# A change to a kernel

A Trainium2 kernel in Tile. Each change is traced through the code before it is run; then its result is given, and at the end why.

## The inputs

From the reference program:

~~~python
D_MODEL = 2048
BATCH = 1
SEQ = 256
DEPTH = 2
HEAD_DIM = 128
GDN_HEADS = 8
ATT_HEADS = 8
GDN_WIDTH = GDN_HEADS * HEAD_DIM
ATT_WIDTH = ATT_HEADS * HEAD_DIM
MIX_WIDTH = GDN_WIDTH + ATT_WIDTH
GDN_CONV = 4
GDN_CHUNK = 64
KV_RANK = 256
IDX_HEADS = 16
IDX_DIM = 64
INDEX_TOPK = 256
Q_BLOCK = 128
ROPE_THETA = 10000.0
D_FF = 5632
FFN_CONV = 3
LN_EPS = 1e-5
RMS_EPS = 1e-6
DN_ALPHA = (2 * DEPTH) ** 0.25
DN_BETA = (8 * DEPTH) ** -0.25
PROJ_SIZES = (GDN_WIDTH, GDN_WIDTH, GDN_WIDTH, GDN_WIDTH, GDN_HEADS, GDN_HEADS,
              ATT_WIDTH, KV_RANK, IDX_HEADS * IDX_DIM, IDX_DIM, IDX_HEADS)
PROJ_WIDTH = sum(PROJ_SIZES)
kernel_name = "hymba_gdn_dsa_convffn_deepnorm"
_drawn_inputs = setup_inputs
def setup_inputs(seed: int = 0) -> dict:
    key = jax.random.key(seed)
    ks = jax.random.split(key, 20)
    L = DEPTH
    nrm = jax.random.normal
    dt = jnp.exp(jax.random.uniform(ks[4], (L, GDN_HEADS), minval=np.log(1e-3), maxval=np.log(1e-1)))
    return {
        "x": nrm(ks[0], (BATCH, SEQ, D_MODEL), jnp.float32),
        "w_in": nrm(ks[1], (L, D_MODEL, PROJ_WIDTH), jnp.float32) * D_MODEL ** -0.5,
        "gdn_conv_w": nrm(ks[2], (L, GDN_CONV, 3 * GDN_WIDTH), jnp.float32) * GDN_CONV ** -0.5,
        "gdn_a_log": jnp.log(jax.random.uniform(ks[3], (L, GDN_HEADS), minval=1.0, maxval=16.0)),
        "gdn_dt_bias": dt + jnp.log(-jnp.expm1(-dt)),
        "gdn_norm_w": 1.0 + 0.02 * nrm(ks[5], (L, HEAD_DIM), jnp.float32),
        "kv_norm_w": 1.0 + 0.02 * nrm(ks[6], (L, KV_RANK), jnp.float32),
        "w_ukv": nrm(ks[7], (L, KV_RANK, 2 * ATT_WIDTH), jnp.float32) * KV_RANK ** -0.5,
        "idx_k_norm_g": 1.0 + 0.02 * nrm(ks[8], (L, IDX_DIM), jnp.float32),
        "idx_k_norm_b": 0.02 * nrm(ks[9], (L, IDX_DIM), jnp.float32),
        "w_out": nrm(ks[10], (L, MIX_WIDTH, D_MODEL), jnp.float32) * (MIX_WIDTH ** -0.5 * DN_BETA),
        "ln1_g": 1.0 + 0.02 * nrm(ks[11], (L, D_MODEL), jnp.float32),
        "ln1_b": 0.02 * nrm(ks[12], (L, D_MODEL), jnp.float32),
        "ffn_up": nrm(ks[13], (L, D_MODEL, 2 * D_FF), jnp.float32) * D_MODEL ** -0.5,
        "ffn_conv_w": nrm(ks[14], (L, FFN_CONV, 2 * D_FF), jnp.float32) * FFN_CONV ** -0.5,
        "ffn_conv_b": 0.02 * nrm(ks[15], (L, 2 * D_FF), jnp.float32),
        "ffn_down": nrm(ks[16], (L, D_FF, D_MODEL), jnp.float32) * (D_FF ** -0.5 * DN_BETA),
        "ln2_g": 1.0 + 0.02 * nrm(ks[17], (L, D_MODEL), jnp.float32),
        "ln2_b": 0.02 * nrm(ks[18], (L, D_MODEL), jnp.float32),
    }
def setup_inputs(seed=0):
    import zlib
    import numpy as np
    out = dict(_drawn_inputs(seed))
    spreads = {}
    factors = {'gdn_norm_w': 8.0,
     'kv_norm_w': 8.0,
     'idx_k_norm_g': 7.604,
     'idx_k_norm_b': 7.776,
     'ffn_conv_b': 6.125}
    for name, (base, spread) in spreads.items():
        noise = np.random.default_rng([zlib.crc32(name.encode()), seed]).standard_normal(out[name].shape)
        drawn = base * np.exp(spread * noise) if base else spread * noise
        out[name] = __import__('jax').numpy.asarray(drawn.astype(out[name].dtype))
    for name, factor in factors.items():
        out[name] = (out[name] * factor).astype(out[name].dtype)
    return out
~~~

## The kernel

This version passes the check below. Parts that the changes do not touch are left out, as marked.

~~~python
import numpy as np
import concourse.bass as bass
import concourse.tile as tile
from concourse import mybir
F32 = mybir.dt.float32
F32R = mybir.dt.float32r
I32 = mybir.dt.int32
AF = mybir.ActivationFunctionType
ALU = mybir.AluOpType
AX = mybir.AxisListType
PSUM = bass.MemoryType.PSUM
DRAM = bass.MemoryType.DRAM
D = 2048
T = 256
P = 128
NH = 8
KT = D // P
DFF = 5632
FT = DFF // P
KC = 8
SUB = 8
RAW = 3
AHEAD = 2
ACC = 5
NSLOT = 33
GWAIT = 4
IWAIT = 4
IRATE = 2
IWAIT2 = 8
MWAIT = 3
YPD = 0
YPD2 = 0
YPL = 1
YPW = 0
YPG = 1
OA = 31
WARM0 = 10
ZB = 3
FOLD = 3
YPK = 1
YP5 = 0
YPC = 0
LNSUB = 6
WARM1 = 1
WARM2 = 1
LEAD = 6
LNQ = 2
LN_EPS = 1e-5
RMS_EPS = 1e-6
NEG = -1.0e30
MARK = -3.0e38
TOPK = 64
ROPE_THETA = 10000.0
PV = {}
_o = 0
for _n, _w in (("convw", 96), ("fcw", 264), ("fcb", 88), ("ln1g", 16), ("ln1b", 16), ("ln2g", 16),
               ("ln2b", 16), ("kvw", 2), ("gnw", 1), ("alog", 8), ("dtb", 8), ("ikg", 64), ("ikb", 64)):
    PV[_n] = (_o, _o + _w)
    _o += _w
NPV = _o
CST = {}
_o = 0
for _n, _w in (("ident", 128), ("tri", 128), ("dmask", 128), ("m32", 128), ("bd", 128), ("cmask", 384),
               ("cos", 256), ("sin", 256), ("icos", 256), ("isin", 256), ("tcos", 128), ("tsin", 128)):
    CST[_n] = (_o, _o + _w)
    _o += _w
NCST = _o
class Unit:
    def __init__(self, src, n, mm, pre=None, post=None, urgent=False):
        self.src, self.n, self.mm, self.pre, self.post, self.urgent = src, n, mm, pre, post, urgent
class Trunk:
    def __init__(self, nc, tc, a, depth, alpha, pools):
        self.nc, self.tc, self.a = nc, tc, a
        self.alpha = alpha
        self.depth = depth
        self.const, self.wp, self.sp, self.acc, self.mx, self.dr = pools
        self.units = []
        self.gens = []
        self.flags = set()
        self.pvt = {}
    def spawn(self, g):
        if next(g, self) is not self:
            self.gens.append(g)
    def step(self):
        for g in list(self.gens):
            if next(g, self) is self:
                self.gens.remove(g)
    def need(self, *names):
        n = 0
        while not all(x in self.flags for x in names):
            self.step()
            n += 1
            assert n < 1000, (names, self.flags)
    def drain(self):
        n = 0
        while self.gens:
            self.step()
            n += 1
            assert n < 1000
    def wait(self, *names):
        while not all(x in self.flags for x in names):
            yield
    def load(self, j):
        u = self.units[j]
        u.raw = self.wp.tile([P, KC * P], F32, tag="raw", name="raw", bufs=RAW)
        if j < KT // 2:
            self.nc.sync.dma_start(self.xT[:, 2 * j:2 * j + 2, :], self.a["xT"][:, 2 * j:2 * j + 2, :])
        elif j == KT // 2:
            self.load_pv(0)
        for o, e in self.pieces(j):
            self.nc.sync.dma_start(u.raw[:, o:e], u.src[:, o:e])
    def load_pv(self, l):
        self.pvt[l] = self.const.tile([P, NPV], F32, tag="pv", name="pv", bufs=1)
        self.nc.sync.dma_start(self.pvt[l], self.a["pv"][l])
    def pieces(self, j):
        n = self.units[j].n
        return ((0, n // 2), (n // 2, n)) if j == 0 else ((0, n),)
    def convert(self, j, after=None):
        nc = self.nc
        u = self.units[j]
        u.hi = self.wp.tile([P, KC * P], F32R, tag="hi", name="hi", bufs=AHEAD + 1)
        u.lo = self.wp.tile([P, KC * P], F32R, tag="lo", name="lo", bufs=AHEAD + 1)
        if after is not None:
            nc.vector.tensor_copy(u.hi[:, 0:1], after)
        for i, (o, e) in enumerate(self.pieces(j)):
            if j == 0:
                self.split(self.X[:, i, :], self.xT[:, i, :])
            nc.scalar.activation(u.hi[:, o:e], u.raw[:, o:e], AF.Copy)
            nc.vector.tensor_tensor(u.lo[:, o:e], u.raw[:, o:e], u.hi[:, o:e].bitcast(F32), op=ALU.subtract)
    def run(self):
        N = len(self.units)
        for j in range(min(RAW, N)):
            self.load(j)
        def ahead(j, after=None):
            if j < N:
                self.convert(j, after)
                if j + RAW < N:
                    self.load(j + RAW)
# ... lines 139 to 162 left out
    def mm3(self, acc, hi, lo, j, xs, first, last, fold=False):
        nc = self.nc
        if fold:
            for n, (w, o) in enumerate(((hi, 0), (hi, 256), (lo, 0))):
                nc.tensor.matmul(acc[:, 0:256], w[:, j * P:(j + 1) * P], xs[:, o:o + 256], start=first and n == 0,
                                 stop=last and n == 2)
            return
        nc.tensor.matmul(acc[:, 0:512], hi[:, j * P:(j + 1) * P], xs[:, 0:512], start=first, stop=last,
                         skip_group_check=True)
        nc.tensor.matmul(acc[:, 256:512], lo[:, j * P:(j + 1) * P], xs[:, 0:256], start=False, stop=last,
                         skip_group_check=True)
    def newacc(self):
        return self.acc.tile([P, 512], F32, tag="acc", name="acc")
    def group(self, src, xs, nk, pre, done, nf=4):
        kk = KC // nf
        accs = []
        def unit(c):
            def mm(hi, lo):
                if c == 0:
                    accs.extend(self.newacc() for _ in range(nf))
                for q in range(kk):
                    k = c * kk + q
                    for f in range(nf):
                        self.mm3(accs[f], hi, lo, q * nf + f, xs(k), k == 0, k == nk - 1)
                    yield
            def post():
                for f in range(nf):
                    done(f, accs[f])
            return Unit(src[:, c * KC * P:(c + 1) * KC * P], KC * P, mm, lambda: pre(c),
                        post if c == nk // kk - 1 else None)
        self.units.extend(unit(c) for c in range(nk // kk))
    def single(self, src, xs, nk, done, pre=None, urgent=False, fold=False):
        box = {}
        def unit(c0, n):
            def mm(hi, lo):
                if c0 == 0:
                    box["acc"] = self.newacc()
                for q in range(n):
                    if fold and urgent and c0 + n == nk and q == LNQ:
                        self.st = [self.bank("st"), self.bank("st")]
                        for st in self.st:
                            self.nc.tensor.matmul(st[:, 0:2], self.ones, self.zero, start=True, stop=False,
                                                  skip_group_check=True)
                    self.mm3(box["acc"], hi, lo, q, xs(c0 + q), c0 + q == 0, c0 + q == nk - 1, fold)
                    if q % SUB == SUB - 1 or q == n - 1:
                        yield
# ... lines 209 to 211 left out
    def t256(self, tag, bufs=2, dt=F32):
        return self.sp.tile([P, 256], dt, tag=tag, name=tag, bufs=bufs)
    def m256(self, name):
        return self.mp.tile([P, 256], F32, tag="m256", name=name, bufs=NSLOT)
    def m512(self, name):
        return self.mp.tile([P, 512], F32, tag="m512", name=name, bufs=3)
    def bank(self, name):
        return self.mx.tile([P, 512], F32, tag="mx", name=name)
    def move(self, dst, src, bit, scale=None):
        nc = self.nc
        if OA & bit:
            nc.scalar.activation(dst, src, AF.Copy, scale=1.0 if scale is None else scale)
        elif scale is None:
            nc.vector.tensor_copy(dst, src)
        else:
            nc.vector.tensor_scalar(dst, src, scale, None, op0=ALU.mult)
    def evac(self, acc, u):
        nc = self.nc
        c = self.t256("c", 4)
        nc.scalar.activation(c, acc[:, 256:512], AF.Copy)
        yield
        nc.vector.tensor_tensor(u, acc[:, 0:256], c, op=ALU.add)
        return u
    def rsqrt(self, y, x, n):
        for _ in self.rsqrt_steps(y, x, n):
            pass
    def rsqrt_steps(self, y, x, n):
        V = self.nc.vector
        t = self.sp.tile([P, 16], I32, tag="rs_t", name="rs_t", bufs=3)[:, 0:n]
        q = self.sp.tile([P, 16], F32, tag="rs_q", name="rs_q", bufs=3)[:, 0:n]
        V.tensor_scalar(t, x.bitcast(I32), 1, None, op0=ALU.logical_shift_right)
        V.tensor_scalar(y.bitcast(I32), t, -1.0, float(0x5F3759DF), op0=ALU.mult, op1=ALU.add)
        for i in range(3):
            V.scalar_tensor_tensor(q, y, -0.5, y, op0=ALU.mult, op1=ALU.mult)
            V.tensor_tensor(q, q, x, op=ALU.mult)
            V.scalar_tensor_tensor(y, q, 1.5, y, op0=ALU.add, op1=ALU.mult)
            if i < 2:
                yield
    def small(self, tag, n=16, bufs=2, dt=F32):
        return self.sp.tile([P, n], dt, tag=tag, name=tag, bufs=bufs)
    def split(self, dst, src):
        nc = self.nc
        nc.scalar.activation(dst[:, 0:256], src, AF.Copy)
        nc.vector.tensor_tensor(dst[:, 256:512], src, dst[:, 0:256].bitcast(F32), op=ALU.subtract)
    def c(self, name):
        lo, hi = CST[name]
        return self.cst[:, lo:hi]
    def pv(self, l, name):
        lo, hi = PV[name]
        return self.pvt[l][:, lo:hi]
    def ln_begin(self, pool):
        self.flags -= {(n, m) for n in ("pre", "sum") for m in range(KT)}
        mix = pool is self.mp
        self.racc = (self.m512("racc") if mix else pool.tile([P, 512], F32, name="racc")).rearrange(
            "p (s t) -> p s t", s=2)
        self.cbc = self.m256("cbc") if mix else pool.tile([P, 256], F32, name="cbc")
        self.mean = self.t256("y", 2)
    def ln_tile(self, m, acc):
        nc = self.nc
        V = nc.vector
# ... lines 272 to 293 left out
        V.tensor_tensor(x, x, c, op=ALU.add)
# ... lines 295 to 300 left out
    def ln_sums(self, vals, stop):
        nc = self.nc
        for st, v in zip(self.st, vals):
            for b in range(2):
                nc.tensor.matmul(st[:, b:b + 1], v[:, b * P:(b + 1) * P], self.inv, start=False, stop=stop,
                                 skip_group_check=True)
    def spread(self, bc, cols):
        for j in range(2):
            self.nc.tensor.matmul(bc[:, j * P:(j + 1) * P], cols[:, j:j + 1].to_broadcast([P, P]), self.c("ident"),
                                  start=True, stop=True, skip_group_check=True)
        return bc
    def warm(self, col, n):
        if n:
            ps = self.newacc()
            for _ in range(n):
                self.nc.tensor.matmul(ps, col.to_broadcast([P, P]), self.cst[:, 0:512], start=True, stop=True)
    def ln_last(self, acc, last):
        nc = self.nc
        V = nc.vector
# ... lines 320 to 329 left out
        V.tensor_tensor(v2, mu, mu, op=ALU.mult)
# ... lines 331 to 343 left out
    def ln_center(self, k, out=False):
        x = self.xT[:, k, :]
        (self.nc.vector if out and k % 4 == 3 and k > LNSUB else self.nc.gpsimd).tensor_tensor(x, x, self.mean, op=ALU.subtract)
    def ln_apply(self, l, gname, bname, k, out):
        nc = self.nc
        V = nc.vector
# ... lines 350 to 368 left out
    def chain_bias(self, l, bname):
        for k in range(KT):
            x = self.xT[:, k, :]
            self.nc.gpsimd.tensor_scalar(x, x, 1.0, self.pv(l, bname)[:, k:k + 1], op0=ALU.mult, op1=ALU.add)
            yield
    def setup(self):
        nc, a = self.nc, self.a
        self.cst = self.const.tile([P, NCST], F32, name="cst")
        self.xT = self.const.tile([P, KT, 256], F32, name="xT")
        self.X = self.const.tile([P, KT, 512], F32R, name="X")
        self.ones = self.const.tile([P, P], F32, name="ones")
# ... lines 380 to 382 left out
        for _ in range(WARM0):
            nc.tensor.matmul(ps[:, 0:P], self.ones, self.ones, start=True, stop=True)
        self.inv = self.const.tile([P, 1], F32, name="inv")
        nc.vector.memset(self.inv, 1.0 / D)
        self.zero = self.const.tile([P, 2], F32, name="zero")
        nc.vector.memset(self.zero, 0.0)
    def conv(self, y, u, w, nt, bias=None):
        nc = self.nc
        last = w[:, nt - 1:nt]
        if bias is None:
            self.move(y, u, 16, last)
        else:
            nc.vector.tensor_scalar(y, u, last, bias, op0=ALU.mult, op1=ALU.add)
        for s in range(1, nt):
            nc.vector.scalar_tensor_tensor(y[:, s:256], u[:, 0:256 - s], w[:, nt - 1 - s:nt - s], y[:, s:256],
                                           op0=ALU.mult, op1=ALU.add)
    def conv_silu(self, l, j, acc, bit):
        nc = self.nc
        if FOLD & bit:
            u = acc[:, 0:256]
        else:
            u = yield from self.evac(acc, self.m256("u"))
        y = self.m256("y")
        self.conv(y, u, self.cwh[:, 4 * j:4 * j + 4], 4)
        yield
        th = self.m256("th")
        nc.scalar.activation(th, y, AF.Tanh)
        yield
        nc.vector.scalar_tensor_tensor(y, th, 1.0, y, op0=ALU.add, op1=ALU.mult)
        return y
    def layer_begin(self, l):
        nc = self.nc
        self.flags.clear()
        self.mpc = self.tc.tile_pool(name=f"mp{l}", bufs=1)
        self.mp = mp = self.mpc.__enter__()
        if l:
            self.load_pv(l)
        self.LT = mp.tile([P, 8, 2, P], F32, name="LT")
        self.kT, self.XB, self.YB, self.zs, self.w, self.S, self.av, self.ak = {}, {}, {}, {}, {}, {}, {}, {}
        self.Xc = mp.tile([P, 8, 2, 32], F32, name="Xc")
        self.Yc = mp.tile([P, 8, 2, 32], F32, name="Yc")
        self.ssk = mp.tile([P, 2, 8], F32, name="ssk")
        self.cL = mp.tile([P, 2, 8], F32, name="cL")
        self.nk = mp.tile([P, 2, 8], F32, name="nk")
        self.cwh = mp.tile([P, 96], F32, name="cwh")
        nc.vector.tensor_scalar(self.cwh, self.pv(l, "convw"), 0.5, None, op0=ALU.mult)
        self.gnwh = mp.tile([P, 1], F32, name="gnwh")
        nc.vector.tensor_scalar(self.gnwh, self.pv(l, "gnw"), 0.5, None, op0=ALU.mult)
        self.idx = mp.tile([P, 384], F32, name="idx")
        self.nidx = 0
    def chain_small(self, l, acc):
        nc = self.nc
        V = nc.vector
        tri, ident = self.c("tri"), self.c("ident")
        u = yield from self.evac(acc, self.m256("u"))
        yield
        pt = self.bank("pt")
        for b in range(2):
            nc.tensor.transpose(pt[:, b * P:(b + 1) * P], u[:, b * P:(b + 1) * P], ident)
        tok = self.tok = self.mp.tile([P, 2, P], F32, name="tok")
        nc.scalar.activation(tok, pt[:, 0:256].rearrange("p (b f) -> p b f", b=2), AF.Copy)
        yield
        av = self.small("av").rearrange("p (b h) -> p b h", b=2)
        V.tensor_tensor(av, tok[:, :, 64:72], self.pv(l, "dtb")[:, None, :].to_broadcast([P, 2, 8]), op=ALU.add)
        av = av.rearrange("p b h -> p (b h)")
        ea = self.small("ea", 8)
        nc.scalar.activation(ea, self.pv(l, "alog"), AF.Exp)
        thb = self.small("thb").rearrange("p (b h) -> p b h", b=2)
        nc.scalar.activation(thb, tok[:, :, 72:80], AF.Tanh, scale=0.5)
        mx0 = self.small("mx0")
        V.tensor_scalar(mx0, av, 0.0, None, op0=ALU.max)
# ... lines 454 to 457 left out
        self.widx = self.mp.tile([P, 2, 16], F32, name="widx")
        V.tensor_scalar(self.widx, tok[:, :, 80:96], 1.0 / 32, None, op0=ALU.mult)
        yield
        self.beta = self.mp.tile([P, 2, 8], F32, name="beta")
        V.tensor_scalar(self.beta, thb, 0.5, 0.5, op0=ALU.mult, op1=ALU.add)
        z = self.small("z")
        V.tensor_scalar(z, e, 2.0, None, op0=ALU.add)
        V.reciprocal(z, z)
        V.tensor_tensor(z, z, e, op=ALU.mult)
        z2 = self.small("z2")
        V.tensor_tensor(z2, z, z, op=ALU.mult)
# ... lines 469 to 474 left out
        V.scalar_tensor_tensor(s, s, 2.0, z, op0=ALU.add, op1=ALU.mult)
        V.tensor_tensor(s, s, mx0, op=ALU.add)
        g = self.mp.tile([P, 16], F32, name="g")
        V.scalar_tensor_tensor(g.rearrange("p (b h) -> p b h", b=2), s.rearrange("p (b h) -> p b h", b=2), -1.0,
                               ea[:, None, :].to_broadcast([P, 2, 8]), op0=ALU.mult, op1=ALU.mult)
        yield
        for _ in range(YPG):
            yield
        pg = self.bank("pg")
        nc.tensor.matmul(pg[0:16, 128:256], g, tri, start=True, stop=True, skip_group_check=True)
        nc.tensor.matmul(pg[:, 0:16], tri, g, start=True, stop=True, skip_group_check=True)
        nc.tensor.matmul(pg[:, 16:32], self.ones, g, start=True, stop=True, skip_group_check=True)
        gr = self.mp.tile([16, P], F32, name="gr")
        V.tensor_copy(gr, pg[0:16, 128:256])
        gd = self.dr.tile([16, P], F32, tag="gd", name="gd")
        nc.gpsimd.dma_start(gd, gr)
        G = self.E = self.mp.tile([P, 16, P], F32, name="G")
        nc.gpsimd.dma_start(G, gd[None, :, :].to_broadcast([P, 16, P]))
        gc = self.mp.tile([P, 32], F32, name="gc")
        V.tensor_copy(gc, pg[:, 0:32])
        ngc = self.mp.tile([P, 16], F32, name="ngc")
        V.tensor_scalar(ngc, gc[:, 0:16], -1.0, None, op0=ALU.mult)
        self.egl = self.mp.tile([P, 8], F32, name="egl")
        V.tensor_tensor(self.egl, gc[:, 16:24], gc[:, 0:8], op=ALU.subtract)
        nc.scalar.activation(self.egl, self.egl, AF.Exp)
        egc = self.mp.tile([P, 8], F32, name="egc")
        nc.scalar.activation(egc, gc[:, 8:16], AF.Exp)
        self.negc = self.mp.tile([P, 8], F32, name="negc")
# ... lines 503 to 505 left out
        for _ in range(GWAIT):
            yield
        self.eG = self.mp.tile([P, 8, P], F32, name="eG")
        nc.scalar.activation(self.eG, G[:, 8:16, :], AF.Exp)
        for q in range(4):
            for j in range(4 * q, 4 * q + 4):
                V.scalar_tensor_tensor(G[:, j, :], G[:, j, :], ngc[:, j:j + 1], self.c("dmask"), op0=ALU.add,
                                       op1=ALU.min)
            nc.scalar.activation(G[:, 4 * q:4 * q + 4, :], G[:, 4 * q:4 * q + 4, :], AF.Exp)
            yield
        self.flags.add("E")
    def chain_kidx(self, l):
        nc = self.nc
        V = nc.vector
        x = self.tok[:, :, 0:64]
        s = self.small("ks", 2)
        V.tensor_reduce(s, x, axis=AX.X, op=ALU.add)
        V.tensor_scalar(s, s, -1.0 / 64, None, op0=ALU.mult)
        d = self.mp.tile([P, 2, 64], F32, name="kd")
        V.tensor_tensor(d, x, s[:, :, None].to_broadcast([P, 2, 64]), op=ALU.add)
        q = self.mp.tile([P, 2, 64], F32, name="kq")
        V.tensor_tensor(q, d, d, op=ALU.mult)
        v = self.small("kv", 2)
        V.tensor_reduce(v, q, axis=AX.X, op=ALU.add)
        V.tensor_scalar(v, v, 1.0 / 64, LN_EPS, op0=ALU.mult, op1=ALU.add)
        kz = self.m512("kz").rearrange("p (w b f) -> p w b f", w=2, b=2)
        nc.gpsimd.memset(kz, 0.0)
        yield
        r = self.small("kr", 2)
        yield from self.rsqrt_steps(r, v, 2)
        yield
        V.tensor_tensor(d, d, r[:, :, None].to_broadcast([P, 2, 64]), op=ALU.mult)
        V.tensor_tensor(d, d, self.pv(l, "ikg")[:, None, :].to_broadcast([P, 2, 64]), op=ALU.mult)
        V.tensor_tensor(d, d, self.pv(l, "ikb")[:, None, :].to_broadcast([P, 2, 64]), op=ALU.add)
        yield
        tcos = self.c("tcos").rearrange("p (b d) -> p b d", b=2)
# ... lines 542 to 544 left out
        V.tensor_tensor(d, d, tcos, op=ALU.mult)
# ... lines 546 to 552 left out
        for _ in range(YPK):
            yield
        pk = self.bank("pk")
        for w in range(2):
            for b in range(2):
                j = 2 * w + b
                nc.tensor.transpose(pk[:, j * P:(j + 1) * P], kz[:, w, b, :], self.c("ident"))
        self.kix = self.mp.tile([P, 2, 256], F32, name="kix")
        nc.scalar.activation(self.kix, pk.rearrange("p (w s) -> p w s", w=2), AF.Copy)
        self.flags.add("kix")
    def chain_k(self, l, h, acc):
        nc = self.nc
        V = nc.vector
        kT = self.kT[h] = yield from self.conv_silu(l, 8 + h, acc, 8 if h >= 3 else 0)
        yield
        yield from self.wait("E")
        pm = self.bank("pm")
        for c in range(2):
            cs = slice(c * P, (c + 1) * P)
            nc.tensor.matmul(pm[:, c * P:(c + 1) * P], kT[:, cs], kT[:, cs], start=True, stop=True,
                             skip_group_check=True)
        ss = self.ssk[:, :, h]
        junk = self.mp.tile([P, P], F32, tag="junk", name="junk", bufs=1)
        for c in range(2):
            V.tensor_tensor_reduce(junk, pm[:, c * P:(c + 1) * P], self.c("ident"), 1.0, RMS_EPS, op0=ALU.mult,
                                   op1=ALU.add, accum_out=self.ssk[:, c, h:h + 1])
        rc = self.small("rc", 2)
        V.reciprocal(rc, ss)
        V.tensor_tensor(self.cL[:, :, h], rc, self.beta[:, :, h], op=ALU.mult)
        for c in range(2):
            V.scalar_tensor_tensor(self.LT[:, h, c, :], pm[:, c * P:(c + 1) * P], self.cL[:, c, h:h + 1],
                                   self.E[:, c * 8 + h, :], op0=ALU.mult, op1=ALU.mult)
        self.flags.add(("k", h))
    def chain_inverse(self, l):
        nc = self.nc
        V = nc.vector
        yield from self.wait(*[("k", h) for h in range(8)])
        d1 = self.dr.tile([16, P, 32], F32, tag="d1", name="d1")
        LT = self.LT.rearrange("p h c i -> p (h c) i")
        for b in range(4):
            s = slice(32 * b, 32 * b + 32)
            nc.gpsimd.dma_start(d1[:, s, :].rearrange("n j i -> j n i"), LT[s, :, s])
        BX = self.mp.tile([64, 2, 32, 32], F32, tag="mixB", name="BX")
        B, X = BX[:, 0], BX[:, 1]
        nc.gpsimd.dma_start(B, d1.rearrange("n (b j) i -> (n b) j i", b=4))
        nc.gpsimd.memset(X, 0.0)
        nc.gpsimd.memset(X.rearrange("p i j -> p (i j)")[:, 0:1024:33], 1.0)
        nkf = self.nk.rearrange("p c h -> p (c h)")
        skf = self.ssk.rearrange("p c h -> p (c h)")
        yield from self.rsqrt_steps(nkf, skf, 16)
        V.tensor_tensor(nkf, nkf, skf, op=ALU.mult)
        for _ in range(IWAIT):
            yield
        for j in range(31):
            n, m = 31 - j, j + 1
            w = self.m256("Wd")[0:64, 0:n * m].rearrange("p (n m) -> p n m", n=n)
            V.tensor_tensor(w, B[:, j, j + 1:32][:, :, None].to_broadcast([64, n, m]),
                            X[:, j:j + 1, 0:m].to_broadcast([64, n, m]), op=ALU.mult)
            V.tensor_tensor(X[:, j + 1:32, 0:m], X[:, j + 1:32, 0:m], w, op=ALU.subtract)
            if j % IRATE == IRATE - 1:
                yield
        V.tensor_copy(B, X.rearrange("p i j -> p j i"))
        d2 = self.dr.tile([16, P, 32], F32, tag="d2", name="d2")
        d3 = self.dr.tile([16, P, 32], F32, tag="d3", name="d3")
        nc.gpsimd.dma_start(d2.rearrange("n (b i) j -> (n b) i j", b=4), X)
        nc.gpsimd.dma_start(d3.rearrange("n (b j) i -> (n b) j i", b=4), B)
        nc.gpsimd.dma_start(self.Xc.rearrange("p h c i -> p (h c) i"), d2.rearrange("n p j -> p n j"))
        nc.gpsimd.dma_start(self.Yc.rearrange("p h c i -> p (h c) i"), d3.rearrange("n p j -> p n j"))
        self.mixB = self.mp.tile([P, 8, 256], F32, tag="mixB", name="mixB")
        for _ in range(IWAIT2):
            yield
        for h in range(8):
            self.spawn(self.chain_merge(l, h))
    def chain_merge(self, l, h):
        nc = self.nc
        V = nc.vector
        ident = self.c("ident")
        if h >= 2:
            yield from self.wait(("m", h - 2))
        LT, Xc, Yc = self.LT[:, h], self.Xc[:, h], self.Yc[:, h]
        XB = self.m256("XB").rearrange("p (c i) -> p c i", c=2)
        YB = self.YB[h] = self.m256("YB").rearrange("p (c i) -> p c i", c=2)
        cm = self.m256("cm").rearrange("p (c i) -> p c i", c=2)
        bd = self.c("bd").rearrange("p (b i) -> p b i", b=4)
        for c in range(2):
            for dst, src in ((YB, Yc), (XB, Xc)):
                nc.gpsimd.tensor_tensor(dst[:, c, :].rearrange("p (b i) -> p b i", b=4),
                                        src[:, c:c + 1, :].to_broadcast([P, 4, 32]), bd, op=ALU.mult)
        nc.gpsimd.tensor_tensor(cm, LT, self.c("m32")[:, None, :].to_broadcast([P, 2, P]), op=ALU.mult)
        for _ in range(MWAIT):
            yield
        def bank(name):
            return self.bank(name).rearrange("p (c n) -> p c n", c=2)
        us = self.mp.tile([P, 2, 64], F32, tag="us", name="us", bufs=2)
        p0 = bank("p0")
        for c in range(2):
            nc.tensor.matmul(p0[:, c, 0:32], cm[:, c, :], Xc[:, c, :], start=True, stop=True, skip_group_check=True)
        V.tensor_copy(us[:, :, 0:32], p0[:, :, 0:32])
        yield
        p1 = bank("p1")
        for c in range(2):
            nc.tensor.matmul(p1[:, c, 0:32], YB[:, c, :], us[:, c, 0:32], start=True, stop=True,
                             skip_group_check=True)
        for s in (32, 96):
            V.tensor_scalar(XB[s:s + 32, :, s - 32:s], p1[s:s + 32, :, 0:32], -1.0, None, op0=ALU.mult)
        yield
        p2 = bank("p2")
        for c in range(2):
            nc.tensor.transpose(p2[:, c, 0:P], XB[:, c, :], ident)
        y64 = self.m256("y64").rearrange("p (c i) -> p c i", c=2)
        nc.scalar.activation(y64, p2[:, :, 0:P], AF.Copy)
        p3 = bank("p3")
        for c in range(2):
            nc.tensor.matmul(p3[:, c, 0:64], LT[0:64, c, :], XB[0:64, c, 0:64], start=True, stop=True,
                             skip_group_check=True)
        us2 = self.mp.tile([P, 2, 64], F32, tag="us", name="us2", bufs=2)
        V.tensor_copy(us2[64:128], p3[64:128, :, 0:64])
        yield
        p4 = bank("p4")
        for c in range(2):
            nc.tensor.matmul(p4[:, c, 0:64], y64[64:128, c, :], us2[64:128, c, :], start=True, stop=True,
                             skip_group_check=True)
        V.tensor_scalar(XB[64:128, :, 0:64], p4[64:128, :, 0:64], -1.0, None, op0=ALU.mult)
        yield
        for _ in range(YP5):
            yield
        p5 = bank("p5")
        for c in range(2):
            nc.tensor.transpose(p5[:, c, 0:P], XB[:, c, :], ident)
        nc.scalar.activation(YB, p5[:, :, 0:P], AF.Copy)
        self.flags.add(("m", h))
    def chain_z(self, l, h, acc):
        nc = self.nc
        if FOLD & 1:
            u = acc[:, 0:256]
        else:
            u = yield from self.evac(acc, self.m256("u"))
            yield
        th = self.m256("th")
        nc.scalar.activation(th, u, AF.Tanh, scale=0.5)
        yield
        self.zs[h] = self.m256("zs")
        nc.vector.scalar_tensor_tensor(self.zs[h], th, 1.0, u, op0=ALU.add, op1=ALU.mult)
    def chain_v(self, l, h, acc):
        nc = self.nc
        V = nc.vector
# ... lines 699 to 703 left out
        for c in range(2):
            nc.tensor.transpose(pv[:, c * P:(c + 1) * P], vT[:, c * P:(c + 1) * P], self.c("ident"))
        nc.tensor.transpose(pv[:, 256:384], self.kT[h][:, 0:P], self.c("ident"))
        vp = self.m256("vp")
        for c in range(2):
            nc.scalar.activation(vp[:, c * P:(c + 1) * P], pv[:, c * P:(c + 1) * P], AF.Copy,
                                 scale=self.nk[:, c, h:h + 1])
        kd = self.mp.tile([P, P], F32, tag="kd0", name="kd0", bufs=2)
# ... lines 712 to 714 left out
        YB = self.YB[h]
# ... lines 716 to 722 left out
        S = self.S[h] = self.mp.tile([P, P], F32, tag="S", name="S", bufs=2)
# ... lines 724 to 730 left out
        for _ in range(YPW):
# ... lines 732 to 737 left out
    def chain_q(self, l, h, acc):
        nc = self.nc
        V = nc.vector
# ... lines 741 to 743 left out
        qd = self.mp.tile([P, P], F32, tag="qd", name="qd", bufs=2)
# ... lines 745 to 769 left out
        junk = self.mp.tile([P, P], F32, tag="junk", name="junk", bufs=1)
# ... lines 771 to 781 left out
            nc.tensor.transpose(pt[:, c * P:(c + 1) * P], yo[:, c * P:(c + 1) * P], self.c("ident"))
# ... lines 783 to 785 left out
    def rope(self, dst, u, cosn, sinn):
        nc = self.nc
        V = nc.vector
        t = self.m256("rt")
        sn = self.c(sinn)
        V.tensor_tensor(t[0:64], u[64:128], sn[64:128], op=ALU.mult)
        V.tensor_tensor(t[64:128], u[0:64], sn[0:64], op=ALU.mult)
        V.tensor_tensor(dst, u, self.c(cosn), op=ALU.mult)
        V.tensor_tensor(dst, dst, t, op=ALU.add)
    def chain_c0(self, l, acc):
        self.cu = [self.m256("cu0"), self.m256("cu1")]
        c = self.t256("c", 4)
        self.nc.scalar.activation(c, acc[:, 256:512], AF.Copy)
        self.nc.vector.tensor_tensor(self.cu[0], acc[:, 0:256], c, op=ALU.add)
        return
        yield
    def chain_latent(self, l, acc):
        nc = self.nc
        V = nc.vector
# ... lines 805 to 808 left out
        for _ in range(YPC):
# ... lines 810 to 814 left out
                nc.tensor.transpose(pt[:, j * P:(j + 1) * P], self.cu[k][:, b * P:(b + 1) * P], self.c("ident"))
# ... lines 816 to 829 left out
        p2 = self.bank("ptd")
# ... lines 831 to 835 left out
        self.cl = [self.mp.tile([P, 512], F32R, name=f"cl{k}") for k in range(2)]
# ... lines 837 to 867 left out
        def post():
            for i in range(2):
                self.spawn(self.chain_kv(l, 2 * p + i, box["accs"][i], box["pv"]))
        self.units.append(Unit(self.a["w_ukv"][l][:, p * 1024:(p + 1) * 1024], 1024, mm, lambda: self.need("latent"),
                               post))
    def chain_kv(self, l, h, acc, pv):
        nc = self.nc
        av = self.av[h] = self.m256("av")
        i = h % 2
        nc.scalar.activation(av.rearrange("p (b d) -> p b d", b=2),
                             pv.rearrange("p (b d) -> p b d", b=2)[:, :, i * P:(i + 1) * P], AF.Copy)
        u = yield from self.evac(acc, self.m256("u"))
        yield
        ak = self.ak[h] = self.m256("ak")
        self.rope(ak, u, "cos", "sin")
        yield
        self.flags.add(("kv", h))
    def chain_iq(self, l, i, acc):
        nc = self.nc
        V = nc.vector
# ... lines 888 to 894 left out
        yield
        yield from self.wait("kix", *((("iq", i - 1),) if i else ()))
        for b in range(2):
            n = P * (b + 1)
# ... lines 899 to 916 left out
    def chain_topk(self, l):
        nc = self.nc
        V = nc.vector
        self.bias = self.mp.tile([P, 384], F32, name="bias")
# ... lines 921 to 929 left out
        V.scalar_tensor_tensor(self.bias, self.bias, NEG, self.c("cmask"), op0=ALU.add, op1=ALU.add)
        self.flags.add("topk")
    def chain_att(self, l, h, acc):
        nc = self.nc
        V = nc.vector
# ... lines 935 to 945 left out
        for _ in range(YPL):
# ... lines 947 to 953 left out
        pe = self.mp.tile([P, 384], F32, tag="pe", name="pe", bufs=2)
# ... lines 955 to 970 left out
            nc.tensor.transpose(pp[:, j * P:(j + 1) * P], pe[:, j * P:(j + 1) * P], self.c("ident"))
        pt = self.mp.tile([P, 384], F32, tag="pt", name="ptp", bufs=2)
# ... lines 973 to 983 left out
        def pre_in(c):
            if l == 0:
                if c == 7:
                    self.layer_begin(l)
                if c >= 4:
                    o = slice((c - 4) * NCST // 4, (c - 3) * NCST // 4)
                    self.nc.sync.dma_start(self.cst[:, o], a["cst"][:, o])
                for k in range(2 * c + 2, min(2 * c + 4, KT)):
                    self.split(self.X[:, k, :], self.xT[:, k, :])
            else:
                for k in range(0 if c == 0 else 2 * c + LEAD, min(2 * c + 2 + LEAD, KT)):
                    self.ln_apply(l - 1, "ln2g", "ln2b", k, False)
        def done_in(f, acc):
            if f == 0:
                if l > 0:
                    self.fpc.__exit__(None, None, None)
                    self.layer_begin(l)
                sp(self.chain_small(l, acc))
            else:
                sp(self.chain_k(l, f - 1, acc))
        self.group(a["w_in_g"][l], xs, KT, pre_in, done_in)
        f = 0
        def nxt(done, fold=0):
            nonlocal f
            self.single(a["w_in"][l][f], xs, KT, done, fold=bool(FOLD & fold))
            f += 1
# ... lines 1010 to 1025 left out
        def ln_done(m, acc, last=False):
            if m == KT - 1:
                return self.ln_last(acc, last)
            sp(self.ln_tile(m, acc))
            if m == KT - 2:
                self.need(("sum", m), ("pre", KT - 1))
                return self.xT[:, m, 0:1]
        def pre_out(c):
            if c == 0:
                self.ln_begin(self.mp)
            self.need(("g", c), ("a", c))
            self.split(self.X[:, 2 * c, :], self.zs[c])
            self.split(self.X[:, 2 * c + 1, :], self.mixB[:, c, :])
# ... lines 1039 to 1041 left out
        def pre_up(c):
            for k in range(0 if c == 0 else 2 * c + LEAD, min(2 * c + 2 + LEAD, KT)):
                self.ln_apply(l, "ln1g", "ln1b", k, False)
        def done_up(f, acc):
            if f == 0:
                self.mpc.__exit__(None, None, None)
                self.ffn_begin(l)
            sp(self.chain_up(l, f // 2, f % 2, acc))
# ... lines 1050 to 1058 left out
    def ffn_begin(self, l):
        V = self.nc.vector
        self.fpc = self.tc.tile_pool(name=f"fp{l}", bufs=1)
        fp = self.fpc.__enter__()
        self.H = fp.tile([P, FT, 512], F32R, name="H")
        self.fw = fp.tile([P, 132], F32, name="fw")
        self.fb = fp.tile([P, 44], F32, name="fb")
        self.yg = {}
        V.tensor_scalar(self.fw, self.pv(l, "fcw")[:, 0:132], 0.5, None, op0=ALU.mult)
        V.tensor_scalar(self.fb, self.pv(l, "fcb")[:, 0:44], 0.5, None, op0=ALU.mult)
        self.ln_begin(fp)
    def chain_up(self, l, j, v, acc):
        nc = self.nc
        V = nc.vector
# ... lines 1073 to 1093 left out
    def finish(self):
        l = self.depth - 1
        for k in range(KT):
            self.ln_apply(l, "ln2g", "ln2b", k, True)
        self.fpc.__exit__(None, None, None)
def trunk(nc, tc, a, depth, alpha):
    with tc.tile_pool(name="const", bufs=1) as const, tc.tile_pool(name="wp", bufs=3) as wp, \
            tc.tile_pool(name="sp", bufs=2) as sp, tc.tile_pool(name="acc", bufs=ACC, space=PSUM) as acc, \
            tc.tile_pool(name="mx", bufs=8 - ACC, space=PSUM) as mx, \
            tc.tile_pool(name="dr", bufs=1, space=DRAM) as dr:
        t = Trunk(nc, tc, a, depth, alpha, (const, wp, sp, acc, mx, dr))
        t.setup()
        for l in range(depth):
            t.plan_layer(l)
        t.run()
        t.finish()
def _constants():
    c = np.zeros((P, NCST), np.float32)
    def put(n, v):
        c[:, CST[n][0]:CST[n][1]] = v
    i = np.arange(P)
    put("ident", np.eye(P))
    put("tri", i[:, None] <= i[None, :])
    put("dmask", np.where(i[:, None] <= i[None, :], 0.0, NEG))
    bj, bi = i[:, None] // 32, i[None, :] // 32
    put("bd", bj == bi)
    put("m32", (bj % 2 == 0) & (bi == bj + 1))
    cm = np.where(i[None, :] <= i[:, None], 0.0, NEG)
    put("cmask", np.concatenate([cm, np.zeros((P, P)), cm], 1))
    def table(dim):
        inv = np.float32(ROPE_THETA) ** (-np.arange(0, dim, 2, dtype=np.float32) / np.float32(dim))
        ang = np.arange(T, dtype=np.float32)[:, None] * inv[None, :].astype(np.float32)
        return np.cos(ang), np.sin(ang)
    co, si = table(P)
    put("cos", np.concatenate([co, co], 1).T)
    put("sin", np.concatenate([si, -si], 1).T)
    co, si = table(64)
    put("icos", np.concatenate([co, co, co, co], 1).T)
    put("isin", np.concatenate([si, si, -si, -si], 1).T)
    tc = np.concatenate([co, co], 1).reshape(2, P, 64).transpose(1, 0, 2).reshape(P, P)
    ts = np.concatenate([-si, si], 1).reshape(2, P, 64).transpose(1, 0, 2).reshape(P, P)
    put("tcos", tc)
    put("tsin", ts)
    return c
def _cols(v):
    return v.reshape(-1, P).T
def _ktiles(w, nk):
    return w.reshape(nk, P, -1)
def _single(w):
    nk, nf = w.shape[0] // P, w.shape[1] // P
    return np.ascontiguousarray(w.reshape(nk, P, nf, P).transpose(2, 1, 0, 3).reshape(nf, P, nk * P))
def _group(w):
    nk, nf = w.shape[0] // P, w.shape[1] // P
    return np.ascontiguousarray(w.reshape(nk, P, nf, P).transpose(1, 0, 2, 3).reshape(P, nk * nf * P))
def layout(i, depth):
    f = {k: np.asarray(v) for k, v in i.items()}
# ... lines 1150 to 1152 left out
    for l in range(depth):
# ... lines 1154 to 1172 left out
        p = np.zeros((P, NPV), np.float32)
        def put(n, v):
            p[:, PV[n][0]:PV[n][1]] = v
        put("convw", f["gdn_conv_w"][l].reshape(4, 24, P).transpose(2, 1, 0).reshape(P, 96))
# ... lines 1177 to 1186 left out
def kernel(**inputs):
# ... lines 1188 to 1192 left out
    a = {k: nc.dram_tensor(k, v.shape, mybir.dt.from_np(v.dtype), kind="ExternalInput").ap()
         for k, v in arrays.items()}
    a["out"] = nc.dram_tensor("out", (P, KT, T), F32, kind="ExternalOutput").ap()
# ... lines 1196 to 1201 left out
~~~

## The check

Each version is built for the chip and then run in the instruction-level simulator with its race detector on. The run must end, and the outputs must be finite and agree with the reference within bounds. A version can fail by a data race, a semaphore race, a deadlock, NaN or inf, wrong values, a read of memory that it has not written, or a refusal by the build. The simulator fills memory that was never written with NaN and refuses most reads of bytes that still belong to an earlier tile. Tile gives a tile its slot at its first write; tiles of one tag take their slots in the order in which the code first writes them, while other ready work may be reordered; a deadlock over slots is found when the kernel is built.

## Change 1, to the kernel above

~~~diff
--- before.py
+++ after.py
@@ -26,9 +26,10 @@
 GWAIT = 4
 IWAIT = 4
 IRATE = 2
-IWAIT2 = 8
+IWAIT1 = 2
+IWAIT2 = 6
 MWAIT = 3
-YPD = 0
+YPD = 2
 YPD2 = 0
 YPL = 1
 YPW = 0
@@ -36,7 +37,7 @@
 OA = 31
 WARM0 = 10
 ZB = 3
-FOLD = 3
+FOLD = 11
 YPK = 1
 YP5 = 0
 YPC = 0
@@ -58,9 +59,10 @@
     PV[_n] = (_o, _o + _w)
     _o += _w
 NPV = _o
+BLOCKS = ((0, 0), (1, 0), (0, 2), (1, 2), (1, 1), (0, 1), (1, 3), (0, 3))
 CST = {}
 _o = 0
-for _n, _w in (("ident", 128), ("tri", 128), ("dmask", 128), ("m32", 128), ("bd", 128), ("cmask", 384),
+for _n, _w in (("ident", 128), ("tri", 128), ("dmask", 128), ("bd", 128), ("cmask", 384),
                ("cos", 256), ("sin", 256), ("icos", 256), ("isin", 256), ("tcos", 128), ("tsin", 128)):
     CST[_n] = (_o, _o + _w)
     _o += _w
@@ -419,8 +421,7 @@
             self.load_pv(l)
         self.LT = mp.tile([P, 8, 2, P], F32, name="LT")
         self.kT, self.XB, self.YB, self.zs, self.w, self.S, self.av, self.ak = {}, {}, {}, {}, {}, {}, {}, {}
-        self.Xc = mp.tile([P, 8, 2, 32], F32, name="Xc")
-        self.Yc = mp.tile([P, 8, 2, 32], F32, name="Yc")
+        self.blk = mp.tile([P, 6, 8, 32], F32, name="blk")
         self.ssk = mp.tile([P, 2, 8], F32, name="ssk")
         self.cL = mp.tile([P, 2, 8], F32, name="cL")
         self.nk = mp.tile([P, 2, 8], F32, name="nk")
@@ -439,7 +440,7 @@
         pt = self.bank("pt")
         for b in range(2):
             nc.tensor.transpose(pt[:, b * P:(b + 1) * P], u[:, b * P:(b + 1) * P], ident)
-        tok = self.tok = self.mp.tile([P, 2, P], F32, name="tok")
+        tok = self.tok = self.m256("tok").rearrange("p (b f) -> p b f", b=2)
         nc.scalar.activation(tok, pt[:, 0:256].rearrange("p (b f) -> p b f", b=2), AF.Copy)
         yield
         av = self.small("av").rearrange("p (b h) -> p b h", b=2)
@@ -484,7 +485,7 @@
         nc.tensor.matmul(pg[0:16, 128:256], g, tri, start=True, stop=True, skip_group_check=True)
         nc.tensor.matmul(pg[:, 0:16], tri, g, start=True, stop=True, skip_group_check=True)
         nc.tensor.matmul(pg[:, 16:32], self.ones, g, start=True, stop=True, skip_group_check=True)
-        gr = self.mp.tile([16, P], F32, name="gr")
+        gr = self.m256("gr")[0:16, 0:P]
         V.tensor_copy(gr, pg[0:16, 128:256])
         gd = self.dr.tile([16, P], F32, tag="gd", name="gd")
         nc.gpsimd.dma_start(gd, gr)
@@ -557,6 +558,7 @@
             for b in range(2):
                 j = 2 * w + b
                 nc.tensor.transpose(pk[:, j * P:(j + 1) * P], kz[:, w, b, :], self.c("ident"))
+        self.tok = None
         self.kix = self.mp.tile([P, 2, 256], F32, name="kix")
         nc.scalar.activation(self.kix, pk.rearrange("p (w s) -> p w s", w=2), AF.Copy)
         self.flags.add("kix")
@@ -587,14 +589,15 @@
         nc = self.nc
         V = nc.vector
         yield from self.wait(*[("k", h) for h in range(8)])
-        d1 = self.dr.tile([16, P, 32], F32, tag="d1", name="d1")
-        LT = self.LT.rearrange("p h c i -> p (h c) i")
-        for b in range(4):
-            s = slice(32 * b, 32 * b + 32)
-            nc.gpsimd.dma_start(d1[:, s, :].rearrange("n j i -> j n i"), LT[s, :, s])
+        d1 = self.dr.tile([8, 8, 32, 32], F32, tag="d1", name="d1")
+        for n, (c, b) in enumerate(BLOCKS):
+            r = slice(32 * b, 32 * b + 32)
+            (nc.sync if n % 2 else nc.gpsimd).dma_start(d1[n].rearrange("h j i -> j h i"), self.LT[r, :, c, r])
         BX = self.mp.tile([64, 2, 32, 32], F32, tag="mixB", name="BX")
         B, X = BX[:, 0], BX[:, 1]
-        nc.gpsimd.dma_start(B, d1.rearrange("n (b j) i -> (n b) j i", b=4))
+        nc.gpsimd.dma_start(B, d1.rearrange("n h j i -> (n h) j i"))
+        for r, q, o in ((0, 32, 32), (64, 96, 32), (0, 64, 64)):
+            nc.gpsimd.dma_start(self.LT[q:q + o, :, 0, r:r + o], self.LT[r:r + o, :, 1, q:q + o])
         nc.gpsimd.memset(X, 0.0)
         nc.gpsimd.memset(X.rearrange("p i j -> p (i j)")[:, 0:1024:33], 1.0)
         nkf = self.nk.rearrange("p c h -> p (c h)")
@@ -612,13 +615,25 @@
             if j % IRATE == IRATE - 1:
                 yield
         V.tensor_copy(B, X.rearrange("p i j -> p j i"))
-        d2 = self.dr.tile([16, P, 32], F32, tag="d2", name="d2")
-        d3 = self.dr.tile([16, P, 32], F32, tag="d3", name="d3")
-        nc.gpsimd.dma_start(d2.rearrange("n (b i) j -> (n b) i j", b=4), X)
-        nc.gpsimd.dma_start(d3.rearrange("n (b j) i -> (n b) j i", b=4), B)
-        nc.gpsimd.dma_start(self.Xc.rearrange("p h c i -> p (h c) i"), d2.rearrange("n p j -> p n j"))
-        nc.gpsimd.dma_start(self.Yc.rearrange("p h c i -> p (h c) i"), d3.rearrange("n p j -> p n j"))
+        d2 = self.dr.tile([8, 32, 8, 32], F32, tag="d2", name="d2")
+        d3 = self.dr.tile([8, 32, 8, 32], F32, tag="d3", name="d3")
+        for n in range(8):
+            q = slice(8 * n, 8 * n + 8)
+            (nc.sync if n % 2 else nc.gpsimd).dma_start(d2[n].rearrange("i h j -> h i j"), X[q])
+        for n in range(8):
+            q = slice(8 * n, 8 * n + 8)
+            (nc.sync if n % 2 else nc.gpsimd).dma_start(d3[n].rearrange("j h i -> h j i"), B[q])
         self.mixB = self.mp.tile([P, 8, 256], F32, tag="mixB", name="mixB")
+        for _ in range(IWAIT1):
+            yield
+        for n, (d, order) in enumerate(((d2, (0, 1, 2, 3)), (d3, (4, 5, 6, 7)), (d2, (0, 5, 1, 4)), (d3, (3, 6, 2, 7)),
+                                        (d3, (0, 5, 2, 7)), (d3, (1, 4, 3, 6)))):
+            if n < 2:
+                nc.sync.dma_start(self.blk[:, n].rearrange("p h j -> p (h j)"),
+                                  d[order[0]:order[3] + 1].rearrange("n i h j -> (n i) (h j)"))
+            else:
+                for q, o in enumerate(order):
+                    nc.sync.dma_start(self.blk[32 * q:32 * q + 32, n], d[o])
         for _ in range(IWAIT2):
             yield
         for h in range(8):
@@ -629,57 +644,41 @@
         ident = self.c("ident")
         if h >= 2:
             yield from self.wait(("m", h - 2))
-        LT, Xc, Yc = self.LT[:, h], self.Xc[:, h], self.Yc[:, h]
-        XB = self.m256("XB").rearrange("p (c i) -> p c i", c=2)
-        YB = self.YB[h] = self.m256("YB").rearrange("p (c i) -> p c i", c=2)
-        cm = self.m256("cm").rearrange("p (c i) -> p c i", c=2)
+        L = self.LT[:, h, 0, :]
+        tiles = []
         bd = self.c("bd").rearrange("p (b i) -> p b i", b=4)
-        for c in range(2):
-            for dst, src in ((YB, Yc), (XB, Xc)):
-                nc.gpsimd.tensor_tensor(dst[:, c, :].rearrange("p (b i) -> p b i", b=4),
-                                        src[:, c:c + 1, :].to_broadcast([P, 4, 32]), bd, op=ALU.mult)
-        nc.gpsimd.tensor_tensor(cm, LT, self.c("m32")[:, None, :].to_broadcast([P, 2, P]), op=ALU.mult)
+        for n in range(3):
+            t = self.m256(("E", "F", "YB")[n]).rearrange("p (c i) -> p c i", c=2)
+            for c in range(2):
+                nc.gpsimd.tensor_tensor(t[:, c, :].rearrange("p (b i) -> p b i", b=4),
+                                        self.blk[:, 2 * n + c, h:h + 1, :].to_broadcast([P, 4, 32]), bd, op=ALU.mult)
+            tiles.append(t)
+        XE, YO, XF, YF, Y0, Y1 = (t[:, c, :] for t in tiles for c in range(2))
+        self.YB[h] = tiles[2]
+        us = self.m256("us")
         for _ in range(MWAIT):
             yield
-        def bank(name):
-            return self.bank(name).rearrange("p (c n) -> p c n", c=2)
-        us = self.mp.tile([P, 2, 64], F32, tag="us", name="us", bufs=2)
-        p0 = bank("p0")
-        for c in range(2):
-            nc.tensor.matmul(p0[:, c, 0:32], cm[:, c, :], Xc[:, c, :], start=True, stop=True, skip_group_check=True)
-        V.tensor_copy(us[:, :, 0:32], p0[:, :, 0:32])
-        yield
-        p1 = bank("p1")
-        for c in range(2):
-            nc.tensor.matmul(p1[:, c, 0:32], YB[:, c, :], us[:, c, 0:32], start=True, stop=True,
-                             skip_group_check=True)
-        for s in (32, 96):
-            V.tensor_scalar(XB[s:s + 32, :, s - 32:s], p1[s:s + 32, :, 0:32], -1.0, None, op0=ALU.mult)
-        yield
-        p2 = bank("p2")
-        for c in range(2):
-            nc.tensor.transpose(p2[:, c, 0:P], XB[:, c, :], ident)
-        y64 = self.m256("y64").rearrange("p (c i) -> p c i", c=2)
-        nc.scalar.activation(y64, p2[:, :, 0:P], AF.Copy)
-        p3 = bank("p3")
-        for c in range(2):
-            nc.tensor.matmul(p3[:, c, 0:64], LT[0:64, c, :], XB[0:64, c, 0:64], start=True, stop=True,
-                             skip_group_check=True)
-        us2 = self.mp.tile([P, 2, 64], F32, tag="us", name="us2", bufs=2)
-        V.tensor_copy(us2[64:128], p3[64:128, :, 0:64])
-        yield
-        p4 = bank("p4")
-        for c in range(2):
-            nc.tensor.matmul(p4[:, c, 0:64], y64[64:128, c, :], us2[64:128, c, :], start=True, stop=True,
-                             skip_group_check=True)
-        V.tensor_scalar(XB[64:128, :, 0:64], p4[64:128, :, 0:64], -1.0, None, op0=ALU.mult)
-        yield
-        for _ in range(YP5):
-            yield
-        p5 = bank("p5")
-        for c in range(2):
-            nc.tensor.transpose(p5[:, c, 0:P], XB[:, c, :], ident)
-        nc.scalar.activation(YB, p5[:, :, 0:P], AF.Copy)
+        p0 = self.bank("p0")
+        nc.tensor.matmul(p0[:, 0:P], L, XE, start=True, stop=True)
+        self.move(us[:, 0:P], p0[:, 0:P], 32)
+        yield
+        p1 = self.bank("p1")
+        nc.tensor.matmul(p1[:, P:256], YO, us[:, 0:P], start=True, stop=True, skip_group_check=True)
+        nc.tensor.matmul(p1[:, 0:P], us[:, 0:P], YO, start=True, stop=True, skip_group_check=True)
+        for dst, r, q, o in ((XF, 32, 32, P), (XF, 96, 0, P + 32)):
+            self.move(dst[r:r + 32, r - 32:r], p1[q:q + 32, o:o + 32], 64, -1.0)
+        for dst, r, q, o in ((YF, 64, 64, 96), (YF, 0, 96, 64), (Y0, 0, 0, 32), (Y0, 64, 64, 96), (Y1, 0, 32, 0),
+                             (Y1, 64, 96, 64)):
+            self.move(dst[r:r + 32, r + 32:r + 64], p1[q:q + 32, o:o + 32], 64 if dst is YF else 128, -1.0)
+        yield
+        p3 = self.bank("p3")
+        nc.tensor.matmul(p3[:, 0:P], L, XF, start=True, stop=True)
+        self.move(us[:, P:256], p3[:, 0:P], 32)
+        yield
+        p4 = self.bank("p4")
+        nc.tensor.matmul(p4[:, 0:P], us[:, P:256], YF, start=True, stop=True)
+        for dst, q, o in ((Y0, 0, 64), (Y1, 64, 0)):
+            self.move(dst[0:64, 64:P], p4[q:q + 64, o:o + 64], 128, -1.0)
         self.flags.add(("m", h))
     def chain_z(self, l, h, acc):
         nc = self.nc
@@ -1117,7 +1116,6 @@
     put("dmask", np.where(i[:, None] <= i[None, :], 0.0, NEG))
     bj, bi = i[:, None] // 32, i[None, :] // 32
     put("bd", bj == bi)
-    put("m32", (bj % 2 == 0) & (bi == bj + 1))
     cm = np.where(i[None, :] <= i[:, None], 0.0, NEG)
     put("cmask", np.concatenate([cm, np.zeros((P, P)), cm], 1))
     def table(dim):
~~~

### Trace

1. Hunks in order.
- Constants: `IWAIT1 = 2` new, `IWAIT2` 6, `YPD` 2, `FOLD` 11 (bit 8 now set, used by `conv_silu` for k heads 3 to 7).
- `BLOCKS` new; `m32` leaves `CST`, so `NCST` goes from 2304 to 2176.
- `Xc`, `Yc` replaced by `blk` [P, 6, 8, 32].
- `tok` and `gr` move to tag `m256`; `self.tok = None` in `chain_kidx`.
- `chain_inverse`: `d1` regathered by `BLOCKS`, three SBUF-to-SBUF DMAs inside `LT`, `d2`/`d3` reshaped, `blk` filled from them.
- `chain_merge` rewritten: `m256` tiles E, F, YB, us; banks p0, p1, p3, p4; `self.move` with bits 32, 64, 128.
- `_constants` drops `m32`.

2. Constants. The load `slice((c - 4) * NCST // 4, (c - 3) * NCST // 4)` gives four pieces of 544 columns, covering 0 to 2176. `OA = 31`, so bits 32, 64, 128 are clear and every new `move` runs on VectorE, which may read PSUM.

3. FOLD bit 8. `chain_k` passes `8 if h >= 3 else 0`, and `conv_silu` then takes `u = acc[:, 0:256]`. Is that accumulator folded? The group holds f = 0 to 3, that is small plus heads 0 to 2, unfolded, with bit 0: these still use `evac`. Heads 3 to 7 come from `nxt(done, fold)`, which sets `fold=bool(FOLD & fold)`; those calls are in the left-out part of `plan_layer` and cannot be checked. In `conv` the taps read one PSUM tensor and one SBUF tensor, a legal pair.

4. Space. `blk` is 6·8·32·4 = 6144 bytes per partition. Removed: `Xc`, `Yc` 4096, `tok` 1024, `gr` 512, tag `us` 2·512 = 1024, `m32` 512: 7168. Net 1024 less. `m256` pressure: a merge held XB, YB, cm, y64 and now holds E, F, YB, us, four each. `tok` holds one slot until its last reader in `chain_kidx`, early in the layer; `widx` is copied out of it. The full count against `NSLOT = 33` cannot be formed from the printed lines.

5. Diagonal blocks. Write Dcb for block b of chunk c. `d1[n]` gets `LT[r, :, c, r]` as (j, h, i), shape 32×8×32 on both sides. `B` partition 8n+h holds block `BLOCKS[n]` of head h: n0 D00, n1 D10, n2 D02, n3 D12, n4 D11, n5 D01, n6 D13, n7 D03. The elimination is unchanged; `X[q]` is (h, i, j), matching `d2[n].rearrange("i h j -> h i j")`. `d2` holds the inverse X, `d3` its transpose Y.

6. Packing in `LT`. `LT[j, h, c, i]` holds L transposed, nonzero for j ≤ i. Trip (0,32,32): chunk 1 rows 0:32, columns 32:64 go to chunk 0 rows 32:64, columns 0:32. Trip (64,96,32): chunk 1 block (2,3) goes to rows 96:128, columns 64:96. Trip (0,64,64): chunk 1 rows 0:64, columns 64:128 go to rows 64:128, columns 0:64. Destinations are disjoint, lie below the diagonal where `chain_k` wrote zeros, and miss the diagonal blocks that `d1` reads. Sources are chunk 1, destinations chunk 0. Call the packed matrix M.

7. `blk`. n=0: `d2[0:4]`, rows (n i), gives XE = diag(X00, X10, X02, X12). n=1: `d3[4:8]`, YO = diag(Y11, Y01, Y13, Y03). n=2: (0,5,1,4), XF = diag(X00, X01, X10, X11). n=3: (3,6,2,7), YF = diag(Y12, Y13, Y02, Y03). n=4: Y0 = diag(Y00, Y01, Y02, Y03). n=5: Y1 = diag(Y10, Y11, Y12, Y13). All six planes and 128 partitions are written; the merges are traced after these DMAs, so Tile orders the reads. The `bd` multiply writes all 256 columns of E, F, YB.

8. First level. us = Mᵀ·XE, block (a,b) = M[b,a]ᵀ·XE_b. Block (1,0) = L0[1,0]·X00. Block (0,1) = L1[1,0]·X10. Block (3,2) = L0[3,2]·X02. Block (2,3) = L1[3,2]·X12. `p1[:, P:256]` = YOᵀ·us: block (1,0) = X01·L0[1,0]·X00, block (0,1) = X11·L1[1,0]·X10. `p1[:, 0:P]` is its transpose. The second `start=True` clears bits only, and as the Trainium skill page "PSUM — Partial Sum Buffer" states, data stays; nothing accumulates afterwards.

9. The eight moves, by value.
- `(XF, 32, 32, P)`: block (1,0) into XF[32:64, 0:32], chunk 0's lower block. Right.
- `(XF, 96, 0, P + 32)`: block (0,1) into XF[96:128, 64:96], chunk 1's. Right.
- `(YF, 64, 64, 96)`: transposed half (2,3) = (3,2)ᵀ, chunk 0 upper pair, into YF[64:96, 96:128], where Y02, Y03 sit. Right.
- `(YF, 0, 96, 64)`: (2,3)ᵀ, chunk 1, into YF[0:32, 32:64], beside Y12, Y13. Right.
- Y0 takes (1,0)ᵀ and (3,2)ᵀ; Y1 takes (0,1)ᵀ from q=32 and (2,3)ᵀ from q=96. All agree.

`dst is YF` tests the same object bound at unpacking; either bit leads to VectorE.

10. Second level. us2 = Mᵀ·XF in 64-blocks: (1,0) = L0 lower-left · chunk 0 top inverse; (0,1) = L1 lower-left · chunk 1 top inverse. p4 = us2ᵀ·YF: (0,1) = us2[1,0]ᵀ·YF_1, with YF_1 chunk 0's bottom transposed inverse, read at `p4[0:64, 64:128]` into Y0. (1,0) at `p4[64:128, 0:64]` uses YF_0, chunk 1's, into Y1[0:64, 64:128]. The chunk-1 entries packed inside M's diagonal 64-blocks reach only diagonal blocks of us2 and p4, and those of p4 are not copied. Both results are the negated upper-right block, as `YB` held before.

11. Operand legality. Do the partition-shifted moves build? Inputs start at 0, 32, 96, 64 and outputs at other multiples of 32: 0→96, 96→0, 32→0, 96→64 with 32 partitions, 64→0 with 64. Each has one tensor input, from PSUM, and an immediate scalar. The Trainium skill page "VectorE: DVE Perf Modes" names a refusal only for differing starts among SBUF inputs, and its held model treats input and output quadrants separately. The 64-wide move is aligned half to half, as `t[0:64]` from `u[64:128]` in `rope`. No refusal follows from the printed lines; this stays the least closed point.

12. Reads and order. Every PSUM read lies in a region a matmul wrote: p0, p3, p4 columns 0:128, p1 0:256. `us` halves are written before their matmuls. Each bank is allocated, written and read between two yields, so the three `mx` slots free. `mixB` waits for the 16 DMAs reading `BX`, none of which depends on it. The sync-queue DMAs wait on work that, of the weights, needs only those loaded earlier. Removed code carried no manual waits; `("m", h)` is still set.

13. Weighing. No certain fault was found. Possible, in order met: an `m256` slot deadlock or a refused shifted move at build, then wrong values if the unseen `nxt` calls lack fold 8. The riskiest new access is the in-place packing of `LT`, closed by the slices `self.LT[q:q + o, :, 0, r:r + o]`, all below the diagonal. The version is expected to pass.

Verdict before the run: it passes the check (chance of passing: 66 in 100).

### Result

The version passed the check.

## Why change 1 passed

A near version was refused by the build:

~~~text
ValueError: Not enough space for pool "mp0" with 95.125 kb per partition, max_allocated=0 in MemoryType.SB. There was 94.1875 kb per partition left
  Pool allocated at kernel.py:419
  line 1195, in kernel: trunk(nc, tc, a, depth, float((2 * depth) ** 0.25))
  line 1098, in trunk: with tc.tile_pool(name="const", bufs=1) as const, tc.tile_pool(name="wp", bufs=3) as wp, \
~~~

From that version to this one:

~~~diff
--- before.py
+++ after.py
@@ -63,5 +63,5 @@
 CST = {}
 _o = 0
-for _n, _w in (("ident", 128), ("tri", 128), ("dmask", 128), ("m32", 128), ("bd", 128), ("cmask", 384),
+for _n, _w in (("ident", 128), ("tri", 128), ("dmask", 128), ("bd", 128), ("cmask", 384),
                ("cos", 256), ("sin", 256), ("icos", 256), ("isin", 256), ("tcos", 128), ("tsin", 128)):
     CST[_n] = (_o, _o + _w)
@@ -441,5 +441,5 @@
         for b in range(2):
             nc.tensor.transpose(pt[:, b * P:(b + 1) * P], u[:, b * P:(b + 1) * P], ident)
-        tok = self.tok = self.mp.tile([P, 2, P], F32, name="tok")
+        tok = self.tok = self.m256("tok").rearrange("p (b f) -> p b f", b=2)
         nc.scalar.activation(tok, pt[:, 0:256].rearrange("p (b f) -> p b f", b=2), AF.Copy)
         yield
@@ -486,5 +486,5 @@
         nc.tensor.matmul(pg[:, 0:16], tri, g, start=True, stop=True, skip_group_check=True)
         nc.tensor.matmul(pg[:, 16:32], self.ones, g, start=True, stop=True, skip_group_check=True)
-        gr = self.mp.tile([16, P], F32, name="gr")
+        gr = self.m256("gr")[0:16, 0:P]
         V.tensor_copy(gr, pg[0:16, 128:256])
         gd = self.dr.tile([16, P], F32, tag="gd", name="gd")
@@ -559,4 +559,5 @@
                 j = 2 * w + b
                 nc.tensor.transpose(pk[:, j * P:(j + 1) * P], kz[:, w, b, :], self.c("ident"))
+        self.tok = None
         self.kix = self.mp.tile([P, 2, 256], F32, name="kix")
         nc.scalar.activation(self.kix, pk.rearrange("p (w s) -> p w s", w=2), AF.Copy)
@@ -1116,5 +1117,4 @@
     bj, bi = i[:, None] // 32, i[None, :] // 32
     put("bd", bj == bi)
-    put("m32", (bj % 2 == 0) & (bi == bj + 1))
     cm = np.where(i[None, :] <= i[:, None], 0.0, NEG)
     put("cmask", np.concatenate([cm, np.zeros((P, P)), cm], 1))
~~~

The tightest place was SBUF space for pool `mp0`. The rule comes from the message: the pool must fit in the space left, and the near version asked for 95.125 kb per partition with 94.1875 kb left, 960 bytes short.

The new tile `blk` ([P, 6, 8, 32], fp32) takes 6144 bytes per partition. It replaces `Xc` and `Yc` (2048 each) and tag `us` (2 · 512), 5120 in all, so the near version's `mp` is 1024 bytes larger than the original kernel's. That put the original at 96384 bytes against 96448 left, a margin of 64.

Three edits win the room back. `tok = self.tok = self.m256("tok")` drops a 1024-byte tile, and `gr = self.m256("gr")[0:16, 0:P]` drops a 512-byte one. Both now borrow slots of tag `m256`, whose size is fixed by `bufs=NSLOT`. That brings `mp0` to 97408 − 1536 = 95872 bytes. Removing `("m32", 128)` from `CST` shrinks `cst` by 512 bytes, which by this count raises the space left to 96960. The margin is 1088 bytes, computed, since no message prints it. The `tok` move alone would leave 64 bytes, and `gr` with `m32` alone likewise (not run).

The price is two more users of the 33 `m256` slots; the build found no deadlock over them.

The trace in hindsight. Step 4 decided it: 6144 added against 7168 removed, net 1024 less, which with the message's figures turns a margin of 64 bytes into 1088. Steps 5 to 10 closed the values. Step 3 rested on the left-out `nxt` calls, and step 4 left the `m256` count unformed. The result settles the open doubts for the check: the outputs agreed with the reference within bounds under `FOLD = 11`, 33 slots sufficed, and the partition-shifted moves of step 11 were built. Their behaviour on a chip is not run.

To carry over. When a change swaps tiles in a nearly full SBUF pool, add the bytes per partition gained and freed, constants included. Where one-off tiles move into a shared tag to save room, check that tag's slot count against the tiles live at once.
